# A change to a kernel

A Trainium2 kernel in raw Bass. Each change is traced through the code before it is run; then its result is given, and at the end why.

## The inputs

From the reference program:

~~~python
D_MODEL = 1024
BATCH = 1
SEQ = 512
DEPTH = 2
N_MIXERS = 2
HEAD_DIM = 128
N_MAIN_HEADS = 12
N_MEM_HEADS = 4
N_MEM = 256
INNER = (N_MAIN_HEADS + N_MEM_HEADS) * HEAD_DIM
MAIN_W = N_MAIN_HEADS * HEAD_DIM
MEM_W = N_MEM_HEADS * HEAD_DIM
RET_KEY_DIM = HEAD_DIM // 2
BLOCK_Q = 128
RET_CHUNK = 128
ROPE_BASE = 10000.0
EPS = 1e-6
NEG = -1e30
FOX_IN = 3 * MAIN_W + N_MAIN_HEADS + MEM_W + INNER
RET_IN = 2 * N_MAIN_HEADS * RET_KEY_DIM + MAIN_W + MEM_W + INNER
N_FOX = len(range(0, DEPTH, N_MIXERS))
N_RET = len(range(1, DEPTH, N_MIXERS))
DEPTH_2 = 1
CHUNK = 64
CONV_A_GROUPS = 8
CONV_A_GROUP_DIM = D_MODEL // 16
CONV_A_DIM = CONV_A_GROUPS * CONV_A_GROUP_DIM
CONV_A_WIDTH = 3
DN_HEADS = 4
DN_HEAD_DIM = D_MODEL // 8
DN_DIM = DN_HEADS * DN_HEAD_DIM
DN_CONV_WIDTH = 4
MIX_DIM = CONV_A_DIM + DN_DIM
IN_PROJ_DIM = 3 * CONV_A_DIM + 4 * DN_DIM + 2 * DN_HEADS
N_GROUPS = 4
EXPERTS_PER_GROUP = 8
N_EXPERTS = N_GROUPS * EXPERTS_PER_GROUP
TOP_K = 2
def setup_inputs(seed=0):
    out = dict(first_inputs(seed))
    for name, value in second_inputs(seed + 1).items():
        if name != "x":
            out[name + "_2"] = value
    return out
def setup_inputs(seed=0):
    import zlib
    import numpy as np
    out = dict(_drawn_inputs(seed))
    spreads = {}
    factors = {'mem_norm_g': 6.966}
    for name, (base, spread) in spreads.items():
        noise = np.random.default_rng([zlib.crc32(name.encode()), seed]).standard_normal(out[name].shape)
        drawn = base * np.exp(spread * noise) if base else spread * noise
        out[name] = __import__('jax').numpy.asarray(drawn.astype(out[name].dtype))
    for name, factor in factors.items():
        out[name] = (out[name] * factor).astype(out[name].dtype)
    return out
~~~

## The kernel

This version passes the check below. Parts that the changes do not touch are left out, as marked.

~~~python
import concourse.bass as bass
from concourse import mybir
from contextlib import ExitStack
F32 = mybir.dt.float32
F32R = mybir.dt.float32r
I32 = mybir.dt.int32
ALU = mybir.AluOpType
ACT = mybir.ActivationFunctionType
AX = mybir.AxisListType
P = 128
S = 512
D = 1024
NT = S // P
KD = D // P
# ... lines 15 to 28 left out
PANEL = 2048
RAW, SPLIT = 2, 3
NG, EPG = 4, 8
NE = NG * EPG
# ... lines 33 to 39 left out
NPAIR = NE // 2
# ... lines 41 to 125 left out
def panel_weights(pn, g):
# ... lines 127 to 153 left out
    return [[w[k * P:(k + 1) * P, c:c + width] for c in cols] for k in range(KD)]
# ... lines 155 to 157 left out
def program(nc, A, out):
# ... lines 159 to 211 left out
    with ExitStack() as ctx:
        top = [16512]
        def at(name, shape, dt=F32, offset=None):
            size = 4
            for n in shape[1:]:
                size *= n
            if offset is None:
                offset = top[0]
                top[0] += (size + 31) // 32 * 32
            t = nc.alloc_sbuf_tensor_at(name, shape, dt, offset=offset)
            return t, offset
        cst, _ = at("cst", [P, C_END])
        x, _ = at("x", [P, NT, D])
        gbc, o_gbc = at("gbc", [P, D])
        rope, _ = at("rope", [P, 2, S], offset=o_gbc)
        wn_raw, _ = at("wn_raw", [P, KD, N_END])
        wn_hi, _ = at("wn_hi", [P, KD, N_END], F32R)
        wn_lo, _ = at("wn_lo", [P, KD, N_END], F32R)
        st_, _ = at("stats", [P, 256])
        w_hi, o_w = at("w_hi", [P, SPLIT, PANEL], F32R)
        w_lo, _ = at("w_lo", [P, SPLIT, PANEL], F32R)
        w_raw, _ = at("w_raw", [P, RAW, PANEL])
        hT_hi, o_hT = at("hT_hi", [P, KD, S], F32R)
        hT_lo, _ = at("hT_lo", [P, KD, S], F32R)
        aux, o_aux = at("aux", [P, 2, 2, S])
        gbx, _ = at("gbx", [P, D], offset=o_aux)
        junk, _ = at("junk", [P, D], offset=o_hT + 24576)
        qT, o_q = at("qT", [P, 2, 2, S])
        kT, _ = at("kT", [P, 2, 2, S])
        v, _ = at("v", [P, 2, NT, 256])
        mT_hi, _ = at("mT_hi", [P, KD, NM], F32R, offset=o_q)
        mT_lo, _ = at("mT_lo", [P, KD, NM], F32R, offset=o_q + 4 * KD * NM)
        zs, o_z = at("zs", [P, 2, 2, S])
        kvS, _ = at("kvS", [P, 2 * NMEM * NM], offset=o_z)
        oT_hi, _ = at("oT_hi", [P, 2, 2, S], F32R)
        oT_lo, _ = at("oT_lo", [P, 2, 2, S], F32R)
        kmT, _ = at("kmT", [P, NMEM, NM])
        vm, _ = at("vm", [P, 2, MEM_W])
        sc1, _ = at("sc1", [P, 4 * NM], offset=top[0] - 8192)
        sc1_b, _ = at("sc1_b", [P, NM], offset=top[0] - 4096)
        sc, o_s = at("sc", [P, 2, S])
        pT, _ = at("pT", [P, 2, S])
        og, _ = at("og", [P, S])
        tz, _ = at("tz", [P, S])
        assert top[0] + 2048 <= nc.sbuf_usable_end
        negc, _ = at("negc", [NMAIN, S], offset=top[0])
        xn, _ = at("xn", [P, 2, D], offset=o_s)
        sq, o_sq = at("sq", [P, S], offset=o_s + 4096)
        rt, _ = at("rt", [P, S], offset=top[0])
        gbr = aux[:].rearrange("p a b s -> p (a b) s")
        gq, _ = at("gq", [P, 4, S], offset=o_q)
        gk, _ = at("gk", [P, 4, S], offset=o_q + 8192)
        gv, _ = at("gv", [P, 4, S], offset=o_q + 16384)
        gz, _ = at("gz", [P, 4, S], offset=o_q + 24576)
        ya_hi, _ = at("ya_hi", [P, 4, S], F32R, offset=o_q + 32768)
        ya_lo, _ = at("ya_lo", [P, 4, S], F32R, offset=o_q + 40960)
        o_f = o_q + 49152
        hb, _ = at("hb", [P, 2, S], offset=o_f)
        sg, _ = at("sg", [P, 2, 520], offset=o_f + 4096)
        tz2, _ = at("tz2", [P, S], offset=o_f + 8256)
        sq2, _ = at("sq2", [P, 4, S], offset=o_f + 10304)
        gT, _ = at("gT", [4, S], offset=o_f)
        vn, _ = at("vn", [P, 4, S], offset=o_f)
        kg, _ = at("kg", [P, 4, S], offset=o_f + 8192)
        kd = gv
        dt_, _ = at("dt", [P, S], offset=o_f + 16384)
        dT, _ = at("dT", [P, S], offset=o_f + 18432)
        dt2, _ = at("dt2", [P, S], offset=o_hT + 16384)
        dT2, _ = at("dT2", [P, S], offset=o_hT + 18432)
        dts, dTs = (dt_, dt2), (dT, dT2)
        bt, _ = at("bt", [P, 2, S], offset=o_gbc)
        bt2, _ = at("bt2", [P, 2, S], offset=o_f + 16384)
        def bt_(n):
            return (bt, bt2)[n % 4 // 2][:, n % 2, :]
        gs, _ = at("gs", [P, 512], offset=top[0])
        toks, _ = at("toks", [P, S], offset=top[0])
        nT, _ = at("nT", [36, S], offset=top[0])
        T_, _ = at("T", [P, 4, S], offset=o_hT)
        TT, _ = at("TT", [P, 4, S], offset=o_hT + 8192)
        U, _ = at("U", [P, 4, S], offset=o_hT + 16384)
        LT, _ = at("LT", [P, 4, S], offset=o_hT + 24576)
        nw, iT, ob = T_, LT, gk
        SS, _ = at("SS", [P, 2, S], offset=o_hT + 16384)
        vnw, _ = at("vnw", [P, 2, S], offset=o_hT + 16384 + 4096)
        yb_hi, _ = at("yb_hi", [P, 4, S], F32R, offset=o_hT)
        yb_lo, _ = at("yb_lo", [P, 4, S], F32R, offset=o_hT + 8192)
        vecs = st_[:, 140:140 + V_END]
        rowc = st_[:, 205:205 + R_END]
# ... lines 300 to 308 stand in the diff
        th, _ = at("th", [P, 2, 256], offset=o_hT)
        sg_, _ = at("msl", [P, 2, 256], offset=o_hT + 2048)
        mid, _ = at("mid", [P, 2, 256], offset=o_hT + 4096)
# ... lines 312 to 319 stand in the diff
            if s < 14:
                return m_a[:, s, :] if s < 6 else m_b[:, s - 6, :]
            return m_c[:, s - 14, :] if s < 16 else m_d[:]
        rb, _ = at("rb", [P, 2048], offset=o_hT)
        rT_hi, _ = at("rT_hi", [P, KD, S], F32R, offset=o_hT + 16384)
        rT_lo, _ = at("rT_lo", [P, KD, S], F32R, offset=o_w + 49152)
        xn_b, _ = at("xn_b", [P, 2, D], offset=o_f)
        junk_r, _ = at("junk_r", [P, D], offset=o_s + 8192)
        def xn_t(n, t):
            return xn[:, t % 2, :] if t < 2 or n != 6 else xn_b[:, t - 2, :]
# ... lines 330 to 333 left out
        oi = 16512 + 4 * C_END + 4 * NT * D + 4 * D
        ti, _ = at("ti", [P, NT], I32, offset=oi)
        di, _ = at("di", [P, 8], I32, offset=oi + 32)
        ix, _ = at("ix", [P, NB, 2], I32, offset=oi + 64)
        ixb = ix[:].bitcast(F32)
        ov, _ = at("ov", [P, NOV + 1], I32, offset=oi + 64 + 8 * NB)
        ix2, _ = at("ix2", [P, NPAIR], I32, offset=oi + 64 + 8 * NB + 4 * (NOV + 1))
        o_tg = oi + 64 + 8 * NB + 4 * (NOV + 1) + 4 * NPAIR
        tg, _ = at("tg", [P, 8, 2], I32, offset=o_tg)
        tgb = tg[:].bitcast(F32)
        ixf, _ = at("ixf", [P, NB], offset=o_tg + 64)
# ... lines 345 to 354 stand in the diff
            fld[name] = rb[:, c0:c0 + NT * n].rearrange("p (t n) -> p t n", t=NT)
            c0 += NT * n
        def col(n):
            nonlocal c0
# ... lines 359 to 387 left out
        PJ = [ctx.enter_context(nc.psum_tensor(f"PJ{i}", [P, D], F32)) for i in range(2)]
        PB = [ctx.enter_context(nc.psum_tensor(f"PB{i}", [P, S], F32)) for i in range(4)]
        PS, PT, PO = PB[0:2], PB[2], PB[3]
        def sem(name):
            return ctx.enter_context(nc.semaphore(name))
# ... lines 393 to 411 left out
        n_xn = sem("n_xn")
# ... lines 413 to 461 left out
        hn_st = [sem("hn_st0"), sem("hn_st1")]
        (r_mm, r_g, r_e, r_E, r_rk, r_dst, r_ov, r_tab, r_sc, r_ix, r_i2, r_set) = [
            sem(n) for n in ("r_mm", "r_g", "r_e", "r_E", "r_rk", "r_dst", "r_ov", "r_tab", "r_sc",
                             "r_ix", "r_i2", "r_set")]
        m_mm, x_tr, x_ca, x_cd = [sem(n) for n in ("m_mm", "x_tr", "x_ca", "x_cd")]
        x_g = [sem("x_g0"), sem("x_g1")]
        h_th, h_sl, h_mid, h_tr, h_cp, y_ev = [sem(n) for n in ("h_th", "h_sl", "h_mid", "h_tr", "h_cp", "y_ev")]
        r_oh, r_hg, r_hc = sem("r_oh"), sem("r_hg"), sem("r_hc")
# ... lines 470 to 503 left out
        def _(sp):
            sp.dma_start(xn[:], A["mem"].rearrange("(t p) d -> p t d", p=P)).then_inc(s_mem, 16)
            sp.dma_start(cst[:, C_ID:C_ID + P], A["cst"][:, C_ID:C_ID + P]).then_inc(s_id, 16)
            kv_back = [n for n, pn in enumerate(panels) if pn["layer"] == 1][0]
            for n, pn in enumerate(panels):
                if n == kv_back:
                    sp.wait_ge(v_done, 16)
                    sp.wait_ge(s_kv, 16)
                    sp.dma_start(kmT[:], A["scr_kv"][:, 0:NMEM * NM].rearrange("p (a b) -> p a b", a=NMEM)
                                 ).then_inc(s_kv, 16)
                    sp.dma_start(vm[:], A["scr_kv"][:, NMEM * NM:].rearrange("p (a b) -> p a b", a=2)
                                 ).then_inc(s_kv, 16)
                if n == 1:
                    sp.dma_start(x[:], A["x"].rearrange("(t p) d -> p t d", p=P)).then_inc(s_x, 16)
                if n == 2:
                    sp.dma_start(cst[:, C_ONE:], A["cst"][:, C_ONE:]).then_inc(s_cst, 16)
                    sp.dma_start(wn_raw[:], A["wn"].rearrange("(k p) n -> p k n", p=P)).then_inc(s_const, 16)
                    sp.dma_start(fb, A["rows"].broadcast_to([P, 20])).then_inc(s_const, 16)
                    sp.dma_start(vecs, A["vecs"]).then_inc(s_const, 16)
                    sp.dma_start(rowc, A["rowc"].broadcast_to([P, R_END])).then_inc(s_const, 16)
                if n >= RAW:
                    sp.wait_ge(hi_done, pieces[n - RAW])
                    sp.wait_ge(lo_done, pieces[n - RAW])
                sp.dma_start(w_raw[:, n % RAW, :], A["w_all"][n]).then_inc(raw_full[n % RAW], 16)
            def load_panel(e, j, n, full):
                one = slice(e, e + 1) if isinstance(e, int) else bass.ds(e, 1)
                sp.dma_start(m_slot(n), A["w_moe"][one, j].rearrange("o p n -> p (o n)")).then_inc(full, 16)
            sp.wait_ge(y_fin, 4)
            sp.wait_ge(mm_done, gdn_step)
            for n, (e, j) in enumerate(PANELS):
                if n == 5:
                    sp.wait_ge(mm_done, o2_first + 8)
                if n == 6:
                    sp.wait_ge(mm_done, NSTEP)
# ... lines 538 to 547 stand in the diff
            sp.wait_ge(r_ov, 1)
            with sp.register("sp_nov") as r:
                sp.reg_load(r, ov[0:1, NOV:NOV + 1])
                with sp.If(sp.snap(r) > 0):
                    sp.wait_ge(m_mm, len(PANELS))
                    for b in range(NOV):
                        with sp.register(f"sp_e{b}") as re:
                            sp.reg_load(re, ov[0:1, b:b + 1])
                            e = nc.s_assert_within(sp.snap(re), 0, NE - 1)
                            for j in range(6):
                                if b:
                                    sp.wait_ge(m_mm, len(PANELS) + 2 * b - (j < 4))
                                load_panel(e, j, j, m_full[j])
            for t in range(NT):
                sp.wait_ge(s_x1, 5 + t)
                sp.dma_start(out[0, t * P:(t + 1) * P, :], x[:, t, :]).then_inc(s_out, 16)
            sp.wait_ge(s_out, 64)
# ... lines 565 to 569 left out
        def _(pool):
            pool.dma_start(gbc[:], A["gains"][2:3, :].broadcast_to([P, D])).then_inc(s_gain, 16)
            for L in range(2):
                if L == 1:
                    pool.wait_ge(s_read, 56)
                pool.dma_start(gbx[:], A["gains"][L:L + 1, :].broadcast_to([P, D])).then_inc(s_gx, 16)
# ... lines 576 to 591 left out
            pool.dma_start(gbc[:], A["gains"][6:7, :].broadcast_to([P, D])).then_inc(s_gain, 16)
            pool.wait_ge(s_read, NUNIT)
            pool.dma_start(gbx[:], A["gains"][3:4, :].broadcast_to([P, D])).then_inc(s_gx, 16)
# ... lines 595 to 614 left out
            pool.dma_start(gbc[:], A["gains"][4:5, :].broadcast_to([P, D])).then_inc(s_gain, 16)
            pool.iota(ti[:], [[P, NT]], base=0, channel_multiplier=1).then_inc(r_set, 1)
            pool.memset(ix[:, :, 0], S).then_inc(r_set, 1)
            pool.memset(ix[:, :, 1], 0).then_inc(r_set, 1)
            pool.wait_ge(r_set, 3)
            pool.dma_start(A["scr_tab"].rearrange("(p b) o -> p b o", p=CAP), ix[0:CAP, :, :]).then_inc(r_tab, 16)
# ... lines 621 to 647 stand in the diff
                pool.reg_load(r, ov[0:1, NOV:NOV + 1])
                with pool.If(pool.snap(r) > 0):
                    pool.wait_ge(x_tr, NPAIR)
                    for b in range(NOV):
                        if b:
                            pool.wait_ge(x_tr, NPAIR + b)
                        gather(CAP, 0, ix[0:CAP, NE + b, 0:1], x_g[0])
        @block.scalar
        def _(act):
            ch = [0]
            def link(ins):
                ch[0] += 1
                ins.then_inc(a_ch, 1)
                act.wait_ge(a_ch, ch[0])
# ... lines 662 to 664 left out
            def split_hi(n, j):
                cnt = panels[n]["n"]
                w = PANEL // cnt
# ... lines 668 to 671 left out
                act.activation(w_hi[:, n % SPLIT, j * w:(j + 1) * w], w_raw[:, n % RAW, j * w:(j + 1) * w],
                               ACT.Copy).then_inc(hi_done, 1)
            def norm_squares(n):
# ... lines 675 to 683 left out
                for t in range(nt):
# ... lines 685 to 689 left out
                    act.activation(sd[:, t:t + 1], ss[:, t:t + 1], ACT.Sqrt, scale=1.0 / D,
                                   bias=epst).then_inc(n_sd, 1)
            def norm_hi(n):
                kind, nt = NORMS[n]
                dst = mT_hi if kind == "mem" else hT_hi
                for q in range(2 * nt):
                    t, hf = q // 2, q % 2
                    act.wait_ge(n_tr, 2 * tiles_before[n] + q + 1)
                    act.activation(dst[:, 4 * hf:4 * hf + 4, t * P:(t + 1) * P],
                                   PB[q % 4][:].rearrange("p (a b) -> p a b", a=4), ACT.Copy).then_inc(n_hi, 1)
            def narrow_out(n, w):
                act.wait_ge(nr_mm, n + 1)
                act.activation(nT[0:w, :], PB[1][0:w, :], ACT.Copy).then_inc(nr_sb, 1)
# ... lines 703 to 707 left out
            def forget_out():
                act.wait_ge(f_cum, 1)
                act.activation(negc[:], PB[1][0:NMAIN, :], ACT.Copy, scale=-1.0).then_inc(f_neg, 1)
            def slot(k, layer):
# ... lines 712 to 716 left out
                if in_layer(k - 1, layer) and units[k - 1]["kind"] != "ret":
# ... lines 718 to 721 left out
                    act.activation(pT[:, (k - 1) % 2, 0:un["w"]], PT[:, 0:un["w"]], ACT.Copy).then_inc(t_copied, 1)
# ... lines 723 to 734 left out
            def evacuate(s):
                st = steps[s]
                L, kind, c, pj = st["layer"], st["kind"], st["c"], PJ[s % 2]
# ... lines 738 to 740 left out
                if kind in ("cq", "ck", "cv"):
# ... lines 742 to 746 left out
                    act.activation(sg[:, m % 2, 3:3 + S], pj[:, 0:S], ACT.Copy).then_inc(freed_act, 1)
                    return
                if kind == "ah":
                    if st["half"]:
                        act.wait_ge(q_fin, 9 + c)
                    act.activation(hb[:, c, :], pj[:, 0:S], ACT.Copy).then_inc(freed_act, 1)
# ... lines 753 to 758 left out
                if kind == "kmT":
                    m = 2 * st["half"] + c
                    dst = kvS[:, m * NM:(m + 1) * NM] if st["src"] else kmT[:, m, :]
                    act.activation(dst, pj[:, 0:NM], ACT.Copy).then_inc(freed_act, 1)
                    return
                if kind == "vm":
# ... lines 765 to 767 left out
                    act.activation(dst, pj[:, 0:256], ACT.Copy).then_inc(freed_act, 1)
# ... lines 769 to 780 left out
                if kind == "q":
                    act.activation(qT[:, g % 2, c, :], pj[:, 0:S], ACT.Copy).then_inc(freed_act, 1)
                elif kind == "k":
                    act.activation(kT[:, g % 2, c, :], pj[:, 0:S], ACT.Copy).then_inc(freed_act, 1)
                elif kind == "v":
                    act.activation(v[:, g % 2, 2 * c:2 * c + 2, :].rearrange("p a b -> p (a b)"), pj[:, 0:S],
                                   ACT.Copy).then_inc(freed_act, 1)
                elif kind == "rqk":
                    act.activation((qT, kT)[c][:, g % 2, 1, :], pj[:, 0:S], ACT.Copy,
# ... lines 790 to 824 left out
            def decay_out():
# ... lines 826 to 828 left out
                act.activation(gT[:], PB[1][0:4, :], ACT.Copy).then_inc(d_gT, 1)
# ... lines 830 to 840 left out
            def delta_net():
                act.wait_ge(q_fin, 12)
                for c in range(4):
                    act.wait_ge(g_tr, c + 1)
                    act.activation(vn[:, c, :], PB[c][:], ACT.Copy, scale=0.5).then_inc(g_vn, 1)
# ... lines 846 to 850 left out
                for l in range(1, NLVL):
                    for c in range(4):
# ... lines 853 to 855 left out
                        act.activation(U[:, c, :], PB[c][:], ACT.Copy).then_inc(g_uc, 1)
                        n += 1
                for c in range(4):
                    act.wait_ge(g_nmm, c + 1)
                    act.activation(nw[:, c, :], PB[c][:], ACT.Copy).then_inc(g_nw, 1)
# ... lines 861 to 864 left out
                for c in range(4):
                    act.wait_ge(g_omm, c + 1)
                    act.activation(ob[:, :, c * P:(c + 1) * P], PB[1][:].rearrange("p (h n) -> p h n", h=4),
                                   ACT.Copy).then_inc(g_oe, 1)
# ... lines 869 to 877 left out
            def y_high(h):
                act.wait_ge(y_t, h + 1)
                act.activation(yb_hi[:, h, :], gz[:, h, :], ACT.Copy).then_inc(y_sd, 1)
# ... lines 881 to 894 left out
            def tile_squares(n, t):
# ... lines 896 to 904 left out
                act.activation(sd[:, t:t + 1], ss[:, t:t + 1], ACT.Sqrt, scale=1.0 / D, bias=epst).then_inc(n_sd, 1)
            def self_squares(t):
                act.wait_ge(freed_dve, dve_freed_layer[1] - (NT - 1 - t))
                link(act.activation(junk_r[:], x[:, t, :], ACT.Square, accum_out=rself[:, t:t + 1]))
                act.activation(rself[:, t:t + 1], rself[:, t:t + 1], ACT.Sqrt, scale=1.0 / D,
                               bias=epst).then_inc(z_sd, 1)
            def tile_hi(n, t):
                dst = rT_hi if n == 6 else hT_hi
                for hf in range(2):
                    act.wait_ge(n_tr, 2 * (tiles_before[n] + t) + hf + 1)
                    act.activation(dst[:, 4 * hf:4 * hf + 4, t * P:(t + 1) * P],
                                   tile_bank(n, t, hf)[:].rearrange("p (a b) -> p a b", a=4),
                                   ACT.Copy).then_inc(n_hi, 1)
# ... lines 918 to 924 left out
            for s, st in enumerate(steps):
# ... lines 926 to 968 left out
                if s == narrow_step - 3:
                    act.wait_ge(s_const, 64)
                    act.activation(wn_hi[:], wn_raw[:], ACT.Copy).then_inc(s_wn, 1)
# ... lines 972 to 980 left out
            def router_logits_out(t):
                ts = slice(t * P, (t + 1) * P)
                act.wait_ge(nr_mm, 3 + t)
                act.activation(nT[0:36, ts], (PB[1], PJ[0])[t % 2][0:36, ts], ACT.Copy).then_inc(nr_sb, 1)
            for t in range(NT):
                router_logits_out(t)
            act.wait_ge(r_g, 1)
# ... lines 988 to 995 stand in the diff
                return act.activation(mT[:, i, :], PB[2 + i][:, 0:256], ACT.Copy)
# ... lines 997 to 1003 stand in the diff
                    mT_copy((e - 1) % 2).then_inc(h_cp, 1)
                if e < NE:
                    act.wait_ge(m_mm, PANEL_NO[e, 3] + 1)
                    if e >= 2:
# ... lines 1008 to 1010 left out
                if p:
                    act.wait_ge(x_tr, p + 1)
                    x_copy_act(p % 2).then_inc(x_ca, 1)
# ... lines 1014 to 1018 left out
            with act.register("act_nov") as r:
                act.reg_load(r, ov[0:1, NOV:NOV + 1])
                with act.If(act.snap(r) > 0):
                    with act.Fori(0, NOV) as b:
                        act.wait_ge(x_tr, b + (NPAIR + 1))
                        x_copy_act(0).then_inc(x_ca, 1)
# ... lines 1025 to 1029 left out
                        act.wait_ge(c_mm, b * 4 + 4 * NPAIR)
                        y_copy(0).then_inc(y_ev, 1)
                    act.wait_ge(c_add, 8 * (NPAIR + NOV))
            link(act.activation(sd[:, 0:1], epst, ACT.Sqrt))
            for t in range(NT):
                act.wait_ge(c_add, 8 * (NPAIR - 1) + 2 * t + 2)
                link(act.activation(PJ[t % 2][:], x[:, t, :], ACT.Square, accum_out=ss[:, t:t + 1]))
                act.activation(sd[:, t:t + 1], ss[:, t:t + 1], ACT.Sqrt, scale=1.0 / D,
                               bias=epst).then_inc(n_sd, 1)
        @block.vector
        def _(dve):
            ch = [0]
            def link(ins):
                ch[0] += 1
                ins.then_inc(v_ch, 1)
                dve.wait_ge(v_ch, ch[0])
            def split_lo(n, j):
                cnt = panels[n]["n"]
                w = PANEL // cnt
# ... lines 1049 to 1052 left out
            def norm_scale(n):
# ... lines 1054 to 1073 left out
                for t in range(nt):
                    root(t)
                    if n == 6 and t >= 2:
                        dve.wait_ge(hn_st[t % 2], 16 * (t // 2))
# ... lines 1078 to 1143 left out
            def gate(k):
                un = units[k]
                L, g, h = un["layer"], un["g"], un["h"]
                par = g % 2
# ... lines 1148 to 1150 left out
                last = dve.scalar_tensor_tensor(og[:], PO[:], 0.5, zs[:, par, h, :], ALU.mult, ALU.mult)
# ... lines 1152 to 1155 left out
            def split_head(un):
                L, g, h = un["layer"], un["g"], un["h"]
                par = g % 2
# ... lines 1159 to 1182 left out
            def rotate(s):
# ... lines 1184 to 1190 left out
                dve.tensor_tensor(rt[:], PJ[s % 2][:, S:2 * S], rope[:, 1, :], ALU.mult).then_inc(freed_dve, 1)
                dve.wait_ge(freed_dve, st["freed"][1])
                buf = (qT, kT)[st["c"]][:, st["g"] % 2]
                link(dve.tensor_tensor(buf[:, 1, :], buf[:, 1, :], rope[:, 0, :], ALU.mult))
                dve.tensor_tensor(buf[:, 0, :], rt[:], buf[:, 1, :], ALU.add).then_inc(rot_done, 1)
# ... lines 1196 to 1378 left out
            def tile_scale(n, t):
# ... lines 1380 to 1394 left out
                dve.scalar_tensor_tensor(xn_t(n, t), x[:, t, :], rstd[:, t:t + 1], gain[:],
# ... lines 1396 to 1487 left out
            F = fld
# ... lines 1489 to 1495 left out
            link(dve.tensor_scalar(w32[:], rowc[:, R_I32:R_I32 + NE], -1.0, float(NE), ALU.mult, ALU.add))
# ... lines 1497 to 1503 left out
            link(dve.tensor_copy(F["L"], PB[0][:, 0:36 * NT].rearrange("p (t n) -> p t n", t=NT)))
            Lg = F["L"][:, :, 0:NG]
            first_max(Lg, NG, gmx, F["gw"], F["goh"], rowc[:, R_W4:R_W4 + NG])
            dve.tensor_tensor(F["gs"], Lg, wide(gmx, NG), ALU.subtract).then_inc(r_g, 1)
            link(dve.tensor_scalar(F["goh"], F["goh"], -1.0, -NEG, ALU.add, ALU.mult))
            Lm = F["Lm"]
            tt(Lm.rearrange("p t (g e) -> p t g e", g=NG),
               F["L"][:, :, NG:NG + NE].rearrange("p t (g e) -> p t g e", g=NG),
               F["goh"].unsqueeze(3).broadcast_to([P, NT, NG, EPG]), ALU.add)
            first_max(Lm, NE, m0, F["w32"], F["E0"], w32[:])
            link(dve.scalar_tensor_tensor(Lm, F["E0"], NEG, Lm, ALU.mult, ALU.add))
            first_max(Lm, NE, m1, F["w32"], F["E1"], w32[:])
            dve.tensor_tensor(F["E"], F["E0"], F["E1"], ALU.add).then_inc(r_E, 1)
            dve.wait_ge(r_e, 1)
            dve.tensor_tensor(de, m1, m0, ALU.subtract).then_inc(r_g, 1)
            red(gsum, F["ge"], ALU.add)
            link(dve.reciprocal(gp, gsum))
            dve.wait_ge(r_set, 1)
# ... lines 1522 to 1531 left out
            def all_tokens(row):
                return row.unsqueeze(1).unsqueeze(1).broadcast_to([P, 2, NT, NE])
            for i, o in enumerate((F["g01"], F["g1"])):
                tt(o, F[f"E{i}"][:, :, 0:2], wide(gates[:, NT * i:NT * i + NT], 2), ALU.mult)
            link(dve.tensor_tensor(F["g01"], F["g01"], F["g1"], ALU.add))
# ... lines 1537 to 1546 stand in the diff
            link(dve.tensor_scalar(ovc, cnt, -1.0 - HALF, 1.0 / CAP, ALU.add, ALU.mult))
            link(dve.tensor_scalar(ovc, ovc, ROUND, ROUND, ALU.add, ALU.max))
            link(dve.tensor_scalar(ovc, ovc, -ROUND, None, ALU.add))
            link(dve.tensor_tensor_scan(ovi, cst[:, C_ONE:C_ONE + NE], ovc, 0.0, ALU.mult, ALU.add))
            tt(ove, ovi, ovc, ALU.subtract)
            per_token(rk, rank.unsqueeze(1).broadcast_to([P, 2, NT, NE]))
# ... lines 1553 to 1555 left out
            link(dve.scalar_tensor_tensor(rk, qk_, -float(CAP), rk, ALU.mult, ALU.add))
            tt(blk, ovk, qk_, ALU.add)
            link(dve.scalar_tensor_tensor(blk, blk, float(NE - 1), ek, ALU.add, ALU.subtract))
            link(dve.tensor_scalar(tq, qk_, 1.0, None, ALU.min))
            tt(blk, blk, tq, ALU.mult)
# ... lines 1561 to 1572 stand in the diff
            link(dve.tensor_reduce(cx[:, 0:NOV], c7, AX.X, ALU.add))
            link(dve.tensor_scalar(cx[:, 0:NOV], cx[:, 0:NOV], float(NE - 1), None, ALU.min))
            link(dve.tensor_copy(cx[:, NOV:NOV + 1], ovi[:, NE - 1:NE]))
            dve.tensor_copy(ov[:], cx).then_inc(r_ov, 1)
            def hidden_silu(i):
                return dve.scalar_tensor_tensor(sg_[:, i, :], th[:, i, :], 1.0, PJ[0][:, S * i:S * i + 256],
                                                ALU.add, ALU.mult)
            def hidden_mid(i, b):
                gate_ = hg01[:, b:b + 1] if b < 2 else hg[:, b:b + 1]
                return dve.scalar_tensor_tensor(mid[:, i, :], sg_[:, i, :], gate_,
                                                PJ[0][:, S * i + 256:S * i + S], ALU.mult, ALU.mult)
            def slot_rows(i, b):
                dve.tensor_scalar(G[:, i, :], toks[:], ixf[:, b:b + 1], None, ALU.is_equal).then_inc(h_G, 1)
            def y_low(i):
                dve.tensor_tensor(yl[:, i, :], PJ[1][:, S * i:S * i + S], yh[:, i, :].bitcast(F32),
                                  ALU.subtract).then_inc(y_lo, 1)
            def add_tile(n, t, banks):
# ... lines 1590 to 1592 left out
                for c in range(2):
                    xc = x[:, t, c * S:(c + 1) * S]
                    dve.tensor_tensor(xc, xc, banks[c][:], ALU.add).then_inc(c_add, 1)
            def last_banks(t):
                return PB[0:2] if t % 2 == 0 else PB[2:4]
            def table_out():
                dve.wait_ge(r_ix, 32)
                for par in range(2):
                    rows = slice(par * CAP, par * CAP + CAP)
                    dve.tensor_copy(ix2[rows, :], ix[rows, par:NE:2, 0]).then_inc(r_i2, 1)
# ... lines 1603 to 1608 left out
            for e in range(NE + 1):
# ... lines 1610 to 1629 left out
                if p:
                    dve.wait_ge(x_tr, p + 1)
                    x_copy_dve(p % 2).then_inc(x_cd, 1)
# ... lines 1633 to 1636 left out
            for t in range(NT):
                add_tile(NPAIR - 1, t, last_banks(t))
            with dve.register("dve_nov") as r:
                dve.reg_load(r, ov[0:1, NOV:NOV + 1])
                with dve.If(dve.snap(r) > 0):
                    for b in range(NOV):
                        dve.wait_ge(x_tr, NPAIR + 1 + b)
                        x_copy_dve(0).then_inc(x_cd, 1)
                        dve.wait_ge(c_mm, 4 * (NPAIR + b))
# ... lines 1646 to 1652 left out
                        for t in range(NT):
                            add_tile(NPAIR + b, t, PB[0:2])
# ... lines 1655 to 1662 left out
        def _(pe):
# ... lines 1664 to 1675 left out
            def narrow(n, c0, w):
                for k in range(KD):
                    last = mm3(pe, PB[1][0:w, :], (wn_hi[:, k, c0:c0 + w], wn_lo[:, k, c0:c0 + w]),
                               (hT_hi[:, k, :], hT_lo[:, k, :]), k == 0, k == KD - 1)
                last.then_inc(nr_mm, 1)
            def narrow_tile(t):
# ... lines 1682 to 1685 left out
                for k in range(KD):
                    last = mm3(pe, PB[1][0:8, ts], (wn_hi[:, k, N_BA:N_BA + 8], wn_lo[:, k, N_BA:N_BA + 8]),
                               (hT_hi[:, k, ts], hT_lo[:, k, ts]), k == 0, k == KD - 1)
# ... lines 1689 to 1704 left out
            def products(s, middle):
                st = steps[s]
                kind, c, n = st["kind"], st["c"], st["panel"]
                pj = PJ[s % 2]
# ... lines 1709 to 1713 left out
                if kind in ("kmT", "q", "k", "rqk", "z", "cq", "ck", "cv", "gz", "ah", "ac", "ab"):
                    wh, wl = w_view(n, KD)
                    rh, rl = (mT_hi, mT_lo) if kind == "kmT" else (hT_hi, hT_lo)
                    wd = NM if kind == "kmT" else S
                    for k in range(KD):
                        if k == KD // 2:
# ... lines 1720 to 1751 left out
                elif kind == "o":
                    wh, wl = w_view(n, 2)
                    par = st["g"] % 2
# ... lines 1755 to 1763 left out
            def scores(k):
                un = units[k]
                par, h, i, w, b = un["g"] % 2, un["h"], un["i"], un["w"], k % 2
# ... lines 1767 to 1804 left out
            def values(k):
                un = units[k]
                par, h, i, w = un["g"] % 2, un["h"], un["i"], un["w"]
# ... lines 1808 to 1941 left out
            def tile_transpose(n, t):
                pe.wait_ge(n_xn, tiles_before[n] + t + 1)
                if n == 5:
                    for hf in range(2):
                        if t or hf:
                            pe.wait_ge(n_lo, 2 * tiles_before[5] + max(2 * t + hf - 2, 0))
                        for a in range(4):
                            k = 4 * hf + a
                            last = pe.transpose(tile_bank(n, t, hf)[:, a * P:(a + 1) * P],
                                                xn_t(n, t)[:, k * P:(k + 1) * P], ident)
# ... lines 1952 to 1956 left out
                for hf in range(2):
                    if t >= back:
                        pe.wait_ge(n_lo, 2 * (tiles_before[n] + t - back) + hf + 1)
                    for a in range(4):
                        k = 4 * hf + a
                        last = pe.transpose(tile_bank(n, t, hf)[:, a * P:(a + 1) * P],
                                            xn_t(n, t)[:, k * P:(k + 1) * P], ident)
                    last.then_inc(n_tr, 1)
            def router_logits(t):
                ts = slice(t * P, (t + 1) * P)
                pe.wait_ge(n_lo, 2 * (tiles_before[6] + t + 1))
                for k in range(KD):
                    last = mm3(pe, (PB[1], PJ[0])[t % 2][0:36, ts], (wn_hi[:, k, N_R:N_R + 36], wn_lo[:, k, N_R:N_R + 36]),
                               (rT_hi[:, k, ts], rT_lo[:, k, ts]), k == 0, k == KD - 1)
# ... lines 1971 to 1975 left out
            for s, st in enumerate(steps):
# ... lines 1977 to 2012 left out
                if s >= 1 and steps[s - 1]["kind"] == "rqk":
                    pe.wait_ge(rr_ready, rope_no(s - 1) + 1)
                    pe.matmul(PJ[(s - 1) % 2][:, S:2 * S], cst[:, C_PERM:C_PERM + P],
# ... lines 2016 to 2040 left out
            E4 = fld["E"]
# ... lines 2042 to 2051 left out
            def pair_transpose(buf):
                for k in range(KD):
                    last = pe.transpose(PB[k // 4][:, (k % 4) * P:(k % 4 + 1) * P], xs[:, buf, k * P:(k + 1) * P],
                                        ident)
                return last
            def gate_up_panel(j, n, i, buf, half):
                w = m_slot(n)
                for kk in range(2):
                    k = 2 * j + kk
                    for c in range(2):
                        last = pe.matmul(PJ[0][c * CAP:(c + 1) * CAP, S * i:S * i + S],
                                         xT[:, buf, k, half * CAP:(half + 1) * CAP],
                                         w[:, kk * D + c * S:kk * D + (c + 1) * S], start=(k == 0), stop=(k == KD - 1))
# ... lines 2065 to 2069 left out
            def down_panel(j, n, i):
                w = m_slot(n)
                for kk in range(2):
                    for c in range(2):
                        last = pe.matmul(PJ[1][c * CAP:(c + 1) * CAP, S * i:S * i + S],
                                         mT[:, i, kk * P + j * CAP:kk * P + (j + 1) * CAP],
                                         w[:, kk * D + c * S:kk * D + (c + 1) * S],
                                         start=(j == 0 and kk == 0), stop=(j == 1 and kk == 1))
                return last
            def combine(n, t, banks, experts):
                parts = [(i, y) for i in experts for y in (yh, yl)]
                for m, (i, y) in enumerate(parts):
                    for c in range(2):
                        rows = slice(c * CAP, (c + 1) * CAP)
                        last = pe.matmul(banks[c][:], G[rows, i, t * P:(t + 1) * P], y[rows, i, :],
                                         start=(m == 0), stop=(m == len(parts) - 1))
                last.then_inc(c_mm, 1)
            def pair_combine(p, t):
# ... lines 2088 to 2090 left out
                if p == NPAIR - 1:
# ... lines 2092 to 2094 left out
                if t == 0:
                    pe.wait_ge(x_ca, min(p + 3, NPAIR))
                    pe.wait_ge(x_cd, min(p + 3, NPAIR))
                else:
                    pe.wait_ge(c_add, 8 * p + 2 * t)
                combine(p, t, PB[0:2], (0, 1))
# ... lines 2101 to 2110 stand in the diff
                pair_transpose(p % 2).then_inc(x_tr, 1)
            F01 = fld["g01"]
# ... lines 2113 to 2129 stand in the diff
                        pe.wait_ge(x_ca, e // 2 + 1)
                        pe.wait_ge(x_cd, e // 2 + 1)
                    if e >= 2:
                        pe.wait_ge(h_mid, e - 1)
                for j in range(4):
# ... lines 2135 to 2141 left out
                        panel_ready(n)
                        gate_up_panel(j, n, e % 2, e // 2 % 2, e % 2).then_inc(m_mm, 1)
                    if e % 2 and e >= 3:
                        pair_combine((e - 3) // 2, j)
                if next_pair(e):
# ... lines 2147 to 2152 stand in the diff
                    for j in range(2):
                        n = PANEL_NO[e - 1, 4 + j]
                        panel_ready(n)
                        down_panel(j, n, (e - 1) % 2).then_inc(m_mm, 1)
            for t in range(NT):
                pair_combine(NPAIR - 1, t)
            with pe.register("pe_nov") as r:
                pe.reg_load(r, ov[0:1, NOV:NOV + 1])
                with pe.If(pe.snap(r) > 0):
                    with pe.Fori(0, NOV) as b:
                        pe.wait_ge(x_g[0], b * 16 + 8 * NPAIR)
                        pe.wait_ge(c_add, b * 8 + 8 * NPAIR)
                        pair_transpose(0).then_inc(x_tr, 1)
                        pe.wait_ge(x_ca, b + (NPAIR + 1))
                        pe.wait_ge(x_cd, b + (NPAIR + 1))
# ... lines 2168 to 2183 left out
                        for t in range(NT):
                            pe.wait_ge(c_add, b * 8 + (8 * NPAIR + 2 * t))
                            combine(NPAIR, t, PB[0:2], (0,))
# ... lines 2187 to 2207 left out
def kernel(**inputs):
# ... lines 2209 to 2216 left out
    dn = g["w_down_2"][0].reshape(NE, 2, 2, P, D)
    cst, rope, decay = constants(np)
    arrays = {
        "x": g["x"][0], "mem": g["mem"][0],
        "w_all": np.stack([packed_panel(np, pn, g) for pn in make_schedule()[0]]),
        "w_moe": np.concatenate([gu.transpose(0, 1, 3, 2, 5, 4, 6).reshape(NE, 4, P, PANEL),
                                 dn.transpose(0, 1, 3, 2, 4).reshape(NE, 2, P, PANEL)], axis=1),
# ... lines 2224 to 2238 left out
    out = nc.dram_tensor("out_0", (1, S, D), F32, kind="ExternalOutput").ap()
    A["scr_tab"] = nc.dram_tensor("scr_tab", (CAP * NB, 2), I32).ap()
    A["scr_h"] = nc.dram_tensor("scr_h", (S, D), F32).ap()
# ... lines 2242 to 2247 left out
~~~

## The check

Each version is built for the chip and then run in the instruction-level simulator with its race detector on. The run must end, and the outputs must be finite and agree with the reference within bounds. A version can fail by a data race, a semaphore race, a deadlock, NaN or inf, wrong values, a read of memory that it has not written, or a refusal by the build. The simulator fills memory that was never written with NaN and refuses most reads of bytes that still belong to an earlier tile.

## Change 1, to the kernel above

~~~diff
--- before.py
+++ after.py
@@ -300,9 +300,9 @@
         m_a, _ = at("m_a", [P, 6, PANEL], offset=o_aux)
         m_b, _ = at("m_b", [P, 8, PANEL], offset=o_w)
         m_c, _ = at("m_c", [P, 2, PANEL], offset=o_hT + 16384)
-        m_d, _ = at("m_d", [P, PANEL], offset=o_f)
         o_m = o_aux + 4 * 6 * PANEL
-        xs, _ = at("xs", [P, 2, D], offset=o_m)
+        m_d, _ = at("m_d", [P, PANEL], offset=o_m)
+        xs, _ = at("xs", [P, 2, D], offset=o_f)
         yh, _ = at("yh", [P, 2, S], F32R, offset=o_s)
         yl, _ = at("yl", [P, 2, S], F32R, offset=o_s + 4096)
         G, _ = at("G", [P, 2, S], F32R, offset=o_s + 8192)
@@ -312,8 +312,6 @@
         mT, _ = at("mT", [P, 2, 256], offset=o_hT + 6144)
         xT, _ = at("xT", [P, 2, KD, P], offset=o_hT + 8192)
         def next_pair(e):
-            if e == 1:
-                return 1
             return e // 2 + 1 if e >= 2 and e % 2 == 0 and e // 2 + 1 < NPAIR else 0
         def m_slot(n):
             s = n % NSLOT
@@ -345,10 +343,10 @@
         hg, _ = at("hg", [P, NB], offset=o_tg + 64 + 4 * NB)
         w32, _ = at("w32", [P, NE], offset=o_tg + 64 + 8 * NB)
         assert o_tg + 64 + 8 * NB + 4 * NE <= oi + 4 * KD * N_END
-        OH, _ = at("OH", [P, NT, P], offset=o_hT + 8192 + 4 * KD * P)
+        OH, _ = at("OH", [P, NT, 2 * P], offset=o_hT + 8192 + 4 * KD * P)
         fld, c0 = {}, 0
         for name, n in (("L", 36), ("gs", 4), ("ge", 4), ("gw", 4), ("goh", 4), ("Lm", 32),
-                        ("w32", 32), ("E0", 32), ("E1", 32), ("E", 32), ("tm", 32), ("tm1", 32), ("r01", 2),
+                        ("w32", 32), ("E0", 32), ("E1", 32), ("E", 32), ("tm", 32), ("tm1", 32), ("r01", 4),
                         ("g01", 2), ("g1", 2)):
             if name == "E0":
                 o_E = c0
@@ -538,10 +536,6 @@
                 if n == 12:
                     sp.wait_ge(r_mm, 1)
                     sp.dma_start(toks[:], A["toks"].broadcast_to([P, S])).then_inc(s_tok, 16)
-                if n == 16:
-                    sp.wait_ge(x_tr, 1)
-                    for par in range(2):
-                        sp.wait_ge(hn_st[par], 16 * NT // 2)
                 if n >= NSLOT:
                     sp.wait_ge(m_mm, n - NSLOT + 1)
                 load_panel(e, j, n, m_full[n % NSLOT])
@@ -621,27 +615,28 @@
             for t in range(NT):
                 pool.wait_ge(n_xn, tiles_before[6] + t + 1)
                 pool.dma_start(A["scr_h"][t * P:(t + 1) * P, :], xn_t(6, t)).then_inc(hn_st[t % 2], 16)
-            pool.memset(xs[:], 0.0).then_inc(r_set, 1)
-            pool.wait_ge(r_set, 4)
             pool.dma_start(gbc[:], A["gains"][5:6, :].broadcast_to([P, D])).then_inc(s_gain, 16)
             pool.wait_ge(r_tab, 16)
             pool.wait_ge(r_dst, 1)
             for n in range(8):
                 pool.indirect_dma_start(A["scr_tab"], bass.IndirectOffsetOnAxis(ap=di[:, n:n + 1], axis=0),
                                         tg[:, n, :], None).then_inc(r_sc, 16)
+            pool.wait_ge(x_tr, 2)
+            pool.wait_ge(hn_st[0], 16 * NT // 2)
+            pool.wait_ge(hn_st[1], 16 * NT // 2)
+            pool.memset(xs[:], 0.0).then_inc(r_set, 1)
+            pool.wait_ge(r_set, 4)
             pool.wait_ge(r_sc, 128)
             for par in range(2):
                 pool.dma_start(ix[par * CAP:par * CAP + CAP, :, :],
                                A["scr_tab"].rearrange("(p b) o -> p b o", p=CAP)).then_inc(r_ix, 16)
             pool.wait_ge(r_i2, 2)
-            pool.wait_ge(hn_st[0], 16 * NT // 2)
-            pool.wait_ge(hn_st[1], 16 * NT // 2)
             def gather(rows, buf, at, done):
                 pool.indirect_dma_start(xs[0:rows, buf, :], None, A["scr_h"],
                                         bass.IndirectOffsetOnAxis(ap=at, axis=0),
                                         bounds_check=S - 1, oob_is_err=False).then_inc(done, 16)
-            for p in range(1, NPAIR):
-                if p >= 3:
+            for p in range(2, NPAIR):
+                if p >= 4:
                     pool.wait_ge(x_tr, p - 1)
                 gather(P, p % 2, ix2[:, p:p + 1], x_g[p % 2])
             with pool.register("pool_nov") as r:
@@ -988,8 +983,8 @@
             act.activation(fld["ge"], fld["gs"], ACT.Exp).then_inc(r_e, 1)
             act.wait_ge(r_g, 2)
             act.activation(de, de, ACT.Exp).then_inc(r_e, 1)
-            def x_copy_act(buf, bank=PB[0]):
-                return act.activation(xT[:, buf, 0:4, :].rearrange("p a b -> p (a b)"), bank[:], ACT.Copy)
+            def x_copy_act(buf, bank=PB[0][:]):
+                return act.activation(xT[:, buf, 0:4, :].rearrange("p a b -> p (a b)"), bank, ACT.Copy)
             def tanh_half(i):
                 return act.activation(th[:, i, :], PJ[0][:, S * i:S * i + 256], ACT.Tanh, scale=0.5)
             def mT_copy(i):
@@ -997,7 +992,11 @@
             def y_copy(i):
                 return act.activation(yh[:, i, :], PJ[1][:, S * i:S * i + S], ACT.Copy)
             act.wait_ge(x_tr, 1)
-            x_copy_act(0, PB[2]).then_inc(x_ca, 1)
+            x_copy_act(0, PB[2][:]).then_inc(x_ca, 1)
+            act.wait_ge(hn_st[0], 16 * NT // 2)
+            act.wait_ge(hn_st[1], 16 * NT // 2)
+            act.wait_ge(x_tr, 2)
+            x_copy_act(1, PJ[1][:, 0:S]).then_inc(x_ca, 1)
             for e in range(NE + 1):
                 if e:
                     act.wait_ge(h_tr, e)
@@ -1537,10 +1536,9 @@
             per_token(ek, all_tokens(rowc[:, R_I32:R_I32 + NE]))
             dve.wait_ge(r_rk, 1)
             rank = PB[1][:, 0:NT * NE].rearrange("p (t n) -> p t n", t=NT)
-            link(dve.tensor_copy(F["r01"], rank[:, :, 0:2]))
+            link(dve.tensor_copy(F["r01"], rank[:, :, 0:4]))
             dve.wait_ge(s_tok, 16)
-            for t in range(NT):
-                for i in range(2):
+            for t, i in [(t, i) for pr in (0, 2) for t in range(NT) for i in (pr, pr + 1)]:
                     dve.tensor_scalar(OH[:, t, i * CAP:(i + 1) * CAP], toks[:, 0:CAP], F["r01"][:, t, i:i + 1],
                                       F["E"][:, t, i:i + 1], ALU.is_equal, ALU.mult).then_inc(r_oh, 1)
             link(dve.tensor_copy(cnt, PB[1][:, NT * NE:(NT + 1) * NE]))
@@ -1561,12 +1559,14 @@
             tt(blk, blk, ek, ALU.add)
             link(dve.scalar_tensor_tensor(tq, rk, float(NB), blk, ALU.mult, ALU.add))
             dve.tensor_copy(di[:], tq).then_inc(r_dst, 1)
-            def x_copy_dve(buf, bank=PB[1]):
-                return dve.tensor_copy(xT[:, buf, 4:8, :].rearrange("p a b -> p (a b)"), bank[:])
+            def x_copy_dve(buf, bank=PB[1][:]):
+                return dve.tensor_copy(xT[:, buf, 4:8, :].rearrange("p a b -> p (a b)"), bank)
             dve.wait_ge(x_tr, 1)
-            x_copy_dve(0, PB[3]).then_inc(x_cd, 1)
+            x_copy_dve(0, PB[3][:]).then_inc(x_cd, 1)
             dve.wait_ge(r_hg, 1)
             dve.tensor_scalar(hg01, PB[0][:, 0:2], 0.5, None, ALU.mult).then_inc(r_hc, 1)
+            dve.wait_ge(x_tr, 2)
+            x_copy_dve(1, PJ[1][:, S:2 * S]).then_inc(x_cd, 1)
             c7 = cmp7.rearrange("p (j e) -> p j e", j=NOV)
             tt(c7, ovi.unsqueeze(1).broadcast_to([P, NOV, NE]),
                rowc[:, R_J:R_J + NOV].unsqueeze(2).broadcast_to([P, NOV, NE]), ALU.is_le)
@@ -2101,10 +2101,10 @@
             def panel_ready(n):
                 pe.wait_ge(m_full[n % NSLOT], 16 * (n // NSLOT + 1))
             def transpose_next(p):
-                pe.wait_ge(x_g[p % 2], 16 * ((p + 1) // 2))
+                pe.wait_ge(x_g[p % 2], 16 * (p // 2))
                 pe.wait_ge(x_ca, p)
                 pe.wait_ge(x_cd, p)
-                if p == 1:
+                if p == 2:
                     pe.wait_ge(r_hc, 1)
                 if p >= 3:
                     pe.wait_ge(c_add, 8 * (p - 2))
@@ -2113,17 +2113,22 @@
             for t in range(NT):
                 pe.wait_ge(n_xn, tiles_before[6] + t + 1)
             pe.wait_ge(r_oh, 2 * NT)
-            for k in range(KD):
-                for t in range(NT):
-                    last = pe.matmul(PB[2 + k // 4][:, (k % 4) * P:(k % 4 + 1) * P],
-                                     xn_t(6, t)[:, k * P:(k + 1) * P], OH[:, t, :], start=(t == 0), stop=(t == NT - 1))
-            last.then_inc(x_tr, 1)
+            def pair_rows(p, banks):
+                for k in range(KD):
+                    for t in range(NT):
+                        last = pe.matmul(banks[k // 4][:, (k % 4) * P:(k % 4 + 1) * P],
+                                         xn_t(6, t)[:, k * P:(k + 1) * P], OH[:, t, p * P:(p + 1) * P],
+                                         start=(t == 0), stop=(t == NT - 1))
+                last.then_inc(x_tr, 1)
+            pair_rows(0, (PB[2][:], PB[3][:]))
             for i in range(2):
                 for t in range(NT):
                     for c in range(2):
                         last = pe.matmul(PB[0][c * CAP:(c + 1) * CAP, i:i + 1], OH[:, t, i * CAP:(i + 1) * CAP],
                                          F01[:, t, i:i + 1], start=(t == 0), stop=(t == NT - 1))
             last.then_inc(r_hg, 1)
+            pe.wait_ge(r_oh, 4 * NT)
+            pair_rows(1, (PJ[1][:, 0:S], PJ[1][:, S:2 * S]))
             for e in range(NE + 1):
                 if e < NE:
                     if e % 2 == 0:
@@ -2147,6 +2152,9 @@
                     transpose_next(next_pair(e))
                 if e:
                     pe.wait_ge(h_cp, e)
+                    if e == 1:
+                        pe.wait_ge(x_ca, 2)
+                        pe.wait_ge(x_cd, 2)
                     if e >= 3:
                         pe.wait_ge(y_ev, e - 2)
                         pe.wait_ge(y_lo, e - 2)
~~~

### Trace

1. The diff in order.
 - `m_d` moves from `o_f` to `o_m`; `xs` moves from `o_m` to `o_f`.
 - `next_pair(1)` now gives 0.
 - `OH` grows to `[P, NT, 2*P]`; `r01` grows from 2 to 4 per tile inside `rb`.
 - SP loses the waits before panel 16.
 - Pool moves the `xs` memset behind `x_tr` 2 and both `hn_st`, and gathers start at p=2.
 - ACT and DVE copy pair 1 from the two halves of `PJ[1]` into `xT` buffer 1; ACT also waits on `hn_st`.
 - DVE builds 16 one-hot blocks.
 - PE forms pair 1 by matmul, changes the `x_g` count and the `r_hc` condition, and waits for `x_ca`/`x_cd` 2 at e=1.

2. Addresses. `aux` is 8192 bytes, so `o_q = o_aux + 8192` and `o_m = o_aux + 49152 = o_q + 40960`. `m_d` takes 8192 bytes and ends at `o_q + 49152 = o_f`. `xs` is 8192 bytes from `o_f`. `kmT` and `vm` are 4096 each, so `o_s = o_f + 8192` and `xs` ends exactly at `o_s`.

3. Can panel 16 overwrite live data at `o_m`, now that its waits are gone? The bytes held `ya_lo` and `oT_lo`, read by PE products. SP has already passed `sp.wait_ge(mm_done, NSTEP)` at n=6. `xs`, the former tenant, has left. `xn_b` is at `o_f` and is no longer touched by this panel. The removed waits protected bytes the load no longer writes.

4. `xs` now shares all of `xn_b`, which holds normalised tiles 2 and 3. Its readers are the stores to `scr_h` and PE's transposes and row matmuls. Pool waits for `hn_st[0]` and `hn_st[1]` at 32: stores t=0,2 give 32 on one, t=1,3 give 32 on the other, each full count. `x_tr` 2 comes from the last matmul of `pair_rows(1)`, and the Trainium skill's TensorE page states that matmuls start and complete in program order, so earlier PE readers are finished too. The memset then raises `r_set` to 4, and Pool waits for it before any gather. This overlap is ordered.

5. Tiles 0 and 1 lie in `xn` at `o_s`, under `yh` and `yl`. PE reads them again in `pair_rows(1)`. `yh` is written by ACT's `y_copy`, after down products that PE issues after `pair_rows(1)`; the stores reading `xn` are covered by the new ACT waits on `hn_st`. `yl` is computed from `yh` after a wait for `y_ev`, hence later. Removing pair 1's gather took away an indirect order on these stores, and the ACT waits replace it.

6. `OH` spans `o_hT + 12288` to `o_hT + 16384`, 4*256*4 = 4096 bytes. `xT` is at `o_hT + 8192` with 4096 bytes per buffer, so `OH` is all of buffer 1. Can a copy into buffer 1 destroy a one-hot still needed? Both copies wait for `x_tr` 2, while the `r_hg` matmuls and `pair_rows(1)`, the last `OH` readers, precede that increment on PE. Buffer 0 does not overlap. `m_c` begins at +16384, just beyond.

7. One-hot order: the list runs pr=0, t=0..3, i=0,1, then pr=2, i=2,3. Eight increments cover pair 0, matching `r_oh >= 8`; sixteen match `4 * NT`. i=3 writes columns 192..255 and reads column 3 of `r01`, copied from `rank[:, :, 0:4]`. Slice `p * P` for p=1 is 128..255, experts 2 and 3, the layout that half 0/1 expects.

8. `rb` moves later fields by 8 floats. Summed: `r01` at 1104..1119, `g01` 1120..1127, `g1` 1128..1135. `E` is at 720..847. Might ACT's `th` (floats 0..511) hit `E0` (464..591) while DVE still reads it? The first gate product waits for `x_cd` 1, issued on DVE after `r_dst`. The later `ovi`, `cmp7` work is above 1136. The column allocations are in left-out lines; their total cannot be formed.

9. PSUM. `PJ[1]` is 4096 bytes, two banks: ACT reads the first and DVE the second, so they do not collide. Old users: router logits use `PB[1]` and `PJ[0]`, and the logits waits on `n_lo` mean the tile banks are evacuated. Next writer is the down product of e=0, at e=1 on bank 0. The added `x_ca` 2 and `x_cd` 2 waits stand before it. `PB[2]`, `PB[3]` remain pair 0's.

10. Copies and transposes. Pre-loop gives `x_tr`=2, `x_ca`=`x_cd`=2. e=2: `transpose_next(2)` needs `x_g[0] >= 16`, which gather 2 gives; `x_ca >= 2` holds; `r_hc` protects `PB[0]`, and `PB[1]`'s count read precedes it on DVE. `x_tr` becomes 3, matching the copies' `p + 1`. e=3: combine 0 waits for `x_ca` 3, which is pair 2's copy. e=4: p=3 needs `x_g[1] >= 16` and `c_add >= 8`, which combine 0's four tiles give. p=15: `16 * 7` = 112 on `x_g[1]`, gathers 3,5,..,15, seven of them.

11. Buffer reuse: copy 2 into `xT[0]` follows e=0 and e=1 on PE; copy 3 into `xT[1]` follows e=3. Gather 4 waits for `x_tr` 3, after transpose 2; gather 5 waits for 4. Overflow waits for `8 * 16` = 128 on `x_g[0]`: seven even gathers give 112, plus 16.

12. Could Pool's early wait close a cycle? Pool waits for `x_tr` 2; PE needs `r_oh` 16, then no Pool step. DVE issues those before `r_dst` and before waiting for `x_tr`. DVE waits for `x_tr` 2 before `table_out`, which waits for `r_ix` 32; Pool reaches that after `x_tr` 2. `toks` arrives at panel 12, ahead of any `m_mm` wait. ACT's waits need only the stores. No cycle. The call site of `table_out` is left out, but it now needs only the same things plus both `hn_st` counts, which need only the stores, and `x_tr` 2, which PE meets before its loop.

13. Operands: fp32 matmul as for pair 0, 128-column outputs inside a bank, and AP arguments sliced again. `xs` rows skipped by the bound check hold zeros or earlier rows, all finite.

14. Forecast: the riskiest new access is the `xs` memset over `xn_b`, closed by `pool.wait_ge(x_tr, 2)` with both `hn_st` waits. The early reuse of `PJ[1]` is closed by the e=1 waits. The small remaining doubt is the unseen `rb` columns. A pass is expected.

Verdict before the run: it passes the check (chance of passing: 88 in 100).

### Result

The version passed the check.

## Why change 1 passed

A near version failed with a data race:

~~~text
RaceCondition: Single-core race (core 0)
WRITE(yh_121) without proper synchronization with prior op READ(xn_83) that updates hn_st0 to 16, but this WRITE only waited on hn_st0 >= 0. The prior op is SDMA packets on SWDGE queue 0 (qPoolDynamic) engines 0,1,2,3,4,5,6,7,8,9,10,11,12,13,14,15 (#23 on engine 0).
Prior Instruction I-1641 :  PL DMACopy wait:S[n_xn]>=15 out=[dt.float32@scr_h_set:[[1024, 128], [1, 1024]]] in=[dt.float32@xn_83_set:[[2048, 128], [1, 1024]]] queue=qPoolDynamic mode=Copy oob_is_err=True cce_op=AluOpType.bypass single_packet=False ant_dge_precooked=False  update:S[hn_st0]+=16
[cut]
~~~

From that version to this one:

~~~diff
--- before.py
+++ after.py
@@ -994,4 +994,6 @@
             act.wait_ge(x_tr, 1)
             x_copy_act(0, PB[2][:]).then_inc(x_ca, 1)
+            act.wait_ge(hn_st[0], 16 * NT // 2)
+            act.wait_ge(hn_st[1], 16 * NT // 2)
             act.wait_ge(x_tr, 2)
             x_copy_act(1, PJ[1][:, 0:S]).then_inc(x_ca, 1)
~~~

The easiest place to break was the memory under `yh`. `xn` and `yh` both start at `o_s`, and Pool's stores of tiles 0 and 1 into `scr_h` read `xn` by DMA. ACT's `y_copy` later writes `yh`. Before the change SP waited for `x_tr` 1 and both `hn_st` semaphores before panel 16. Pool also waited for both before gathering pair 1, whose rows the second pair's transpose needed. The change drops the SP waits and pair 1's gather, and forms pair 1 by matmul from `xn_t(6, t)`, so nothing before the first `y_copy` depends on the stores.

The two added ACT lines, `act.wait_ge(hn_st[0], 16 * NT // 2)` and the same for `hn_st[1]`, wait for 32 on each, the full count of two stores apiece. They stand on the engine that writes `yh`. The near version differs only in lacking them, and its message names exactly this pair: WRITE(yh_121) against READ(xn_83), the write having "only waited on hn_st0 >= 0". The deciding rule, from the message and the DMA skill page, is that a DMA's read is ordered by a wait on its completion semaphore that reaches the writer. `yl` is covered because DVE waits for `y_ev`, which ACT's `y_copy` raises, before `y_low`, so it follows ACT's write.

On a chip. No chip run of this version is shown, and a pass in the simulator leaves that open.

The trace in hindsight. The forecast was right. Step 5 decided it: it named `xn` under `yh` and `yl`, and said the new ACT waits on `hn_st` replace the order lost with pair 1's gather. Step 14 ranked the `xs` memset as the riskiest access instead; the near run shows that the `yh` write was the one this edit had left open. Step 3 says that the removed waits protected bytes the load no longer writes; that is true for `m_d`, and step 5 traces the order lost on `xn` to pair 1's gather, not to those waits. Recounted and right: `o_m = o_q + 40960`, `OH` 4096 bytes, 112 and 128 on the gather semaphores. The doubt about the unseen `rb` columns is settled for the check. The call site of `table_out` was left out; that step used only its known needs.

To carry over. When a gather or a wait before a load is removed, list every later write that it ordered behind an outstanding DMA read of shared SBUF bytes, and find a completion wait that still reaches each writer.
